# A change to a kernel

A Trainium2 kernel in Tile. Each change is traced through the code before it is run; then its result is given, and at the end why.

## The inputs

From the reference program:

~~~python
D_MODEL = 1024
BATCH = 1
SEQ = 512
DEPTH = 2
HEAD_DIM = 64
ROT_DIM = HEAD_DIM // 4
ROPE_THETA = 500000.0
NORM_EPS = 1e-6
Q_BLOCK = 128
D_FF = 2816
SB_HEADS = 4
NSA_HEADS = 8
NSA_GROUPS = 2
NSA_HPG = NSA_HEADS // NSA_GROUPS
NSA_CMP_LEN = 32
NSA_CMP_STRIDE = 16
NSA_CMP_HIDDEN = 2 * HEAD_DIM
NSA_SEL_LEN = 64
NSA_SEL_N = 16
NSA_WINDOW = 512
NSA_FORCED_SCORE = 1.0e4
DSA_HEADS = 4
DSA_IDX_HEADS = 8
DSA_IDX_DIM = 32
DSA_IDX_ROT = DSA_IDX_DIM // 4
DSA_TOPK = 256
SB_W = SB_HEADS * HEAD_DIM
NSA_QW = NSA_HEADS * HEAD_DIM
NSA_KVW = NSA_GROUPS * HEAD_DIM
DSA_QW = DSA_HEADS * HEAD_DIM
IN_WIDTHS = (SB_W, SB_W, SB_W,
             NSA_QW, NSA_KVW, NSA_KVW, NSA_KVW, NSA_KVW, NSA_KVW, NSA_KVW, 3 * NSA_HEADS,
             DSA_QW, HEAD_DIM, HEAD_DIM, DSA_IDX_HEADS * DSA_IDX_DIM, DSA_IDX_DIM, DSA_IDX_HEADS)
D_IN = sum(IN_WIDTHS)
DEPTH_2 = 1
HEADS_PER_GROUP = 8
DILATED_GROUPS = ((128, 1), (512, 4), (2048, 16))
N_GROUPS = len(DILATED_GROUPS)
def setup_inputs(seed=0):
    out = dict(first_inputs(seed))
    for name, value in second_inputs(seed + 1).items():
        if name != "x":
            out[name + "_2"] = value
    return out
def setup_inputs(seed=0):
    import zlib
    import numpy as np
    out = dict(_drawn_inputs(seed))
    spreads = {}
    factors = {'ffn1_norm': 2.922,
     'nsa_q_norm': 8.0,
     'nsa_k_norm': 8.0,
     'dsa_q_norm': 8.0,
     'dsa_k_norm': 8.0,
     'ffn2_norm': 4.012,
     'b_glu_2': 24.033,
     'b_conv_ln_2': 24.805,
     'rel_bias_table_2': 8.0,
     'g_pre_mix_2': 8.0,
     'b_dw_2': 31.689,
     'g_conv_ln_2': 8.0,
     'b_conv_out_2': 37.349,
     'g_post_mix_2': 8.0,
     'g_pre_ffn_2': 7.27,
     'g_post_ffn_2': 8.0}
    for name, (base, spread) in spreads.items():
        noise = np.random.default_rng([zlib.crc32(name.encode()), seed]).standard_normal(out[name].shape)
        drawn = base * np.exp(spread * noise) if base else spread * noise
        out[name] = jnp.asarray(drawn.astype(out[name].dtype))
    for name, factor in factors.items():
        out[name] = (out[name] * factor).astype(out[name].dtype)
    return out
~~~

## The kernel

This version passes the check below. Parts that the changes do not touch are left out, as marked.

~~~python
import contextlib
import math
import numpy as np
import concourse.bass as bass
import concourse.tile as tile
from concourse import mybir
F32 = mybir.dt.float32
F32R = mybir.dt.float32r
I32 = mybir.dt.int32
AF = mybir.ActivationFunctionType
ALU = mybir.AluOpType
AX = mybir.AxisListType
D = 1024
S = 512
DFF = 2816
NEG = -1.0e30
MARK = -3.0e38
UNIT = 1024
RING = 5
NST = 3
LOOK = 3
FSLOTS = 14
R_W = 0
R_O = R_W + RING * 2 * UNIT
R_QK = R_O + 8192
R_KD = R_QK + 4096
R_Q2 = R_KD + 1024
R_K4 = R_Q2 + 2048
R_KC = R_K4 + 512
R_CON = R_KC + 512
R_MG = R_QK
R_SIZE = R_CON + 512
C_ID, C_ONE, C_CM, C_CMP = 0, 128, 256, 768
C_RC, C_RS, C_IC, C_IS, C_CC, C_CS = 896, 960, 1024, 1056, 1088, 1104
C_SIZE = 1120
PAR = 640
A_ST = 0
A_C = A_ST + NST * UNIT
A_PA = A_C + C_SIZE
A_RB = A_PA + PAR
A_SM = A_RB + 512
A_X = A_SM + 336
A_Y = A_X + 4096
M = A_X
M_IQ = M
M_G1 = M_IQ + 1152
M_KR = M_G1 + 640
M_V = M_KR + 1024
M_SV = M_V + 1024
M_NQ = M_SV + 1024
M_SC = M_NQ + 2048
M_P = M_SC + 1152
M_PT = M_P + 2048
M_DQ = M_PT + 1024
A_SIZE = M_DQ + 1024 + 16
def rope_np(pos, rot):
    inv = np.power(np.float32(500000.0),
                   (-np.arange(0, rot, 2, dtype=np.float32) / np.float32(rot)).astype(np.float32)).astype(np.float32)
    ang = (pos.astype(np.float32)[:, None] * inv[None]).astype(np.float32)
    return np.cos(ang.astype(np.float64)).astype(np.float32), np.sin(ang.astype(np.float64)).astype(np.float32)
def const_f():
    c = np.zeros((128, C_SIZE), np.float32)
    p = np.arange(128)
    c[:, C_ID:C_ID + 128] = np.eye(128)
    c[:, C_ONE:C_ONE + 128] = 1.0
    c[:, C_CM + 384:C_CM + 512] = np.where(p[None, :] <= p[:, None], 0.0, NEG)
    for b in range(4):
        t = 128 * b + p
        e = 16 * np.arange(32) + 31
        c[:, C_CMP + 32 * b:C_CMP + 32 * b + 32] = np.where((e[None, :] <= t[:, None]) & (np.arange(32) < 31), 0.0, NEG)
        co, si = rope_np(t, 16)
        c[:, C_RC + 16 * b:C_RC + 16 * b + 16] = np.concatenate([co, co], 1)
        c[:, C_RS + 16 * b:C_RS + 16 * b + 16] = np.concatenate([-si, si], 1)
# ... lines 74 to 80 left out
def const_r():
    c = np.zeros((128, 512), np.float32)
    p = np.arange(128)
    c[:, 0:128] = np.where(p[:, None] >= p[None, :], -1.0, 0.0)
    c[:, 128:256] = -1.0
    c[:, 256:384] = np.eye(128)
    c[:, 384:512] = np.where(p[:, None] < p[None, :], 0.0, NEG)
    return c
class Bank:
    def __init__(self, t):
        self.t = t
class Build:
    def __init__(self, tc, ap, nunits):
        self.tc, self.nc, self.ap, self.nunits = tc, tc.nc, ap, nunits
        self.plan = []
        self.unit, self.upos = 0, 0
        self.prepped = 0
        self.dma_up = 0
        self.flags = set()
        self.bgq = []
        self.an = 0
        self.look = LOOK
    def r(self, off, n):
        return self.ar[:, off:off + n]
    def f(self, off, n):
        return self.af[:, off:off + n]
    def w_dma(self):
        u = self.dma_up
        if u < self.nunits:
            self.nc.sync.dma_start(self.f(A_ST + (u % NST) * UNIT, UNIT), self.ap["wst"][u])
            self.dma_up += 1
    def w_prep(self, upto):
        while self.prepped <= min(upto, self.nunits - 1):
            u = self.prepped
            st = self.f(A_ST + (u % NST) * UNIT, UNIT)
            o = R_W + (u % RING) * 2 * UNIT
            self.nc.scalar.activation(self.r(o, UNIT), st, AF.Copy)
            self.nc.vector.tensor_tensor(self.r(o + UNIT, UNIT), st, self.r(o, UNIT), op=ALU.subtract)
            self.prepped += 1
            self.w_dma()
    def w(self, key, n=128):
        if self.upos + n > UNIT:
            self.unit, self.upos = self.unit + 1, 0
        if self.upos == 0:
            assert self.unit < self.nunits
            self.w_prep(self.unit + self.look)
        o = R_W + (self.unit % RING) * 2 * UNIT + self.upos
        self.plan.append((self.unit, self.upos, key, n))
        self.upos += n
        return self.r(o, n), self.r(o + UNIT, n)
    def w_skip(self):
        if self.upos:
            self.unit, self.upos = self.unit + 1, 0
    def bank(self, ring):
        i = self.ring_pos.get(ring, 0)
        self.ring_pos[ring] = i + 1
        return self.pb[ring[i % len(ring)]]
    def mm3(self, out, w, a, start, stop, act_stationary=False):
        mm = self.nc.tensor.matmul
        if act_stationary:
            w, a = a, w
        mm(out, lhsT=w[0], rhs=a[0], start=start, stop=False, skip_group_check=True)
        mm(out, lhsT=w[0], rhs=a[1], start=False, stop=False, skip_group_check=True)
        mm(out, lhsT=w[1], rhs=a[0], start=False, stop=stop, skip_group_check=True)
    def split(self, hi, lo, src, scale=None):
        if scale is None:
            self.nc.scalar.activation(hi, src, AF.Copy)
            self.nc.vector.tensor_tensor(lo, src, hi, op=ALU.subtract)
        else:
            self.nc.scalar.activation(hi, src, AF.Copy, scale=scale)
            self.nc.vector.scalar_tensor_tensor(lo, src, scale, hi, op0=ALU.mult, op1=ALU.subtract)
    def h(self, k, sl=slice(None)):
        return self.ht[:, 512 * k:512 * k + 512][:, sl], self.ht[:, 4096 + 512 * k:4608 + 512 * k][:, sl]
    def x(self, k):
        return self.f(A_X + 512 * k, 512)
    def sq_acc(self, m, src, acc, tmps, apart=False):
        nc = self.nc
        if m == 0:
            nc.scalar.activation(acc, src, AF.Square)
        else:
            t = tmps[m % len(tmps)]
            nc.scalar.activation(t, src, AF.Square)
            if not (apart and m == 7):
                nc.gpsimd.tensor_tensor(acc, acc, t, op=ALU.add)
    def rsqrt(self, y, v, a, b, iters=3):
        nc = self.nc
        yi = y.bitcast(I32)
        nc.vector.tensor_scalar(yi, v.bitcast(I32), 1, None, op0=ALU.logical_shift_right)
        nc.vector.tensor_scalar(yi, yi, -1.0, float(0x5F3759DF), op0=ALU.mult, op1=ALU.add)
        for _ in range(iters):
            nc.vector.tensor_mul(a, y, v)
            nc.vector.scalar_tensor_tensor(b, a, -0.5, y, op0=ALU.mult, op1=ALU.mult)
            nc.vector.scalar_tensor_tensor(y, b, 1.5, y, op0=ALU.add, op1=ALU.mult)
    def stats_a(self, accs, ps, eps=1e-6, ts=range(4)):
# ... lines 175 to 186 left out
    def bcast(self, cols, dg, ps, out):
        nc = self.nc
        for t in range(cols.shape[-1]):
            nc.vector.tensor_scalar_mul(dg[:, 128 * t:128 * t + 128], self.f(A_C + C_ID, 128), cols[:, t:t + 1])
        nc.tensor.matmul(ps, lhsT=self.f(A_C + C_ONE, 128), rhs=dg, start=True, stop=True)
        nc.scalar.activation(out, ps, AF.Copy)
    def x_done(self, m, gain):
        hi, lo = self.h(m)
        x = self.x(m)
        g = gain[:, m:m + 1]
        self.nc.scalar.activation(hi, x, AF.Copy, scale=g)
        self.nc.vector.scalar_tensor_tensor(lo, x, g, hi, op0=ALU.mult, op1=ALU.subtract)
        self.sq_acc(m, x, self.acc, self.sqt)
    def gen_ffn(self, wgu, wdn, l, done, halves=None):
        nc = self.nc
        Y = A_Y
# ... lines 203 to 206 left out
        def fs(c):
            o = R_O + (c % FSLOTS) * 1024
            return self.r(o, 512), self.r(o + 512, 512)
        def gkey(c, up, k):
            return (wgu, l, np.arange(128 * k, 128 * k + 128), np.arange(128) + 128 * c + up * DFF)
        def evac(c, pg, pu):
            i = c % 2
            nc.vector.tensor_tensor(gs[i], pg, rb, op=ALU.mult)
            nc.scalar.activation(gs[i], gs[i], AF.Silu)
            nc.vector.tensor_tensor(gs[i], pu, gs[i], op=ALU.mult)
            hi, lo = fs(c)
            self.split(hi, lo, gs[i])
# ... lines 219 to 273 left out
    def ffn_add(self, gain, last=None):
        nc = self.nc
        def done(grp, m, ps, t, rb):
            x = self.x(m)
            nc.vector.tensor_tensor(t, ps, rb, op=ALU.mult)
            nc.vector.scalar_tensor_tensor(x, t, 0.5, x, op0=ALU.mult, op1=ALU.add)
            if grp == 1:
                if gain is None:
                    nc.gpsimd.dma_start(self.ap["out"][:, m, :], x)
                else:
                    self.x_done(m, gain)
        return done
    def drive(self, main, side=None):
        alive = True
        def step():
            nonlocal alive
            try:
                next(main)
            except StopIteration:
                alive = False
# ... lines 294 to 301 left out
    def behind(self, first, ins):
        if first is None:
            return ins
        self.tc.add_manual_dep(ins.ins, first.ins.name,
                               mybir.DependencyInfo(mybir.DependencyClass.NoSync, mybir.DependencyReason.DATA),
                               reason="opens the bank")
        return first
    @contextlib.contextmanager
    def late(self, by):
        tc = self.tc
        p = tc.cur_priority
        tc.cur_priority = max(0, p + by)
        yield
        tc.cur_priority = p
    def bg(self, n):
        for _ in range(n):
            if self.bgq:
                self.bgq.pop(0)()
    def gen_mix(self, l):
# ... lines 321 to 330 left out
        def cols(*names):
            return np.concatenate([w[n] for n in names])
        def group(cs, evac, first=False, banks=ring):
            n = len(cs)
            tl = []
# ... lines 336 to 358 left out
        def scaled(dst):
            def evac(t, ps):
                d = dst(t)
                nc.scalar.activation(d, ps[:, 0:d.free_size()], AF.Copy, scale=rc[:, t:t + 1])
            return evac
        def v4(o, n, i0=0, i1=None):
            return lambda t: self.f(o + t * n, n)[:, i0:i1]
        def tunit(name, cs, evac, ps=None):
            ps = ps or self.bank(ring)
            for k in range(8):
                self.mm3(ps, self.w((name, l, np.arange(128 * k, 128 * k + 128), cs)), self.h(k), k == 0, k == 7)
                yield
            with self.late(-5000):
                evac(ps)
        def tmp2(i, o):
            return self.f(o + (i % 2) * 512, 512)
        def tmp4(i):
            return self.f(M_NQ + (i % 4) * 512, 512)
        def ev1(t, ps):
            for o, n, p in ((M_IQ + t * 288, 288, 0), (M_G1 + t * 160, 160, 288)):
                nc.scalar.activation(self.f(o, n), ps[:, p:p + n], AF.Copy, scale=rc[:, t:t + 1])
# ... lines 380 to 384 left out
        def blk(kv, hl):
            return 1122 * (2 * kv + hl)
# ... lines 387 to 392 left out
            def evac(ps):
                t = tmp4(kv)
                nc.vector.tensor_tensor(t, ps, rb, op=ALU.mult)
                for g in range(2):
                    sl = slice(64 * g, 64 * g + 64)
                    o = 544 * g
                    self.split(stk[sl, blk(kv, 0) + o:blk(kv, 0) + o + 512],
                               stk[sl, blk(kv, 1) + o:blk(kv, 1) + o + 512], t[sl])
                b = stk[:, blk(kv, 0):blk(kv, 0) + 2244].rearrange("p (h n) -> p h n", h=2)
                nc.gpsimd.dma_start(b[64:128, :, 0:511], b[0:64, :, 1:512])
                nc.gpsimd.dma_start(b[0:64, :, 545:1057], b[64:128, :, 544:1056])
# ... lines 404 to 406 left out
        def ev_sb(i):
            def evac(ps):
                t = tmp4(2 + i)
                nc.vector.tensor_tensor(t, ps, rb, op=ALU.mult)
                self.split(self.r(R_QK + i * 1024, 512), self.r(R_QK + i * 1024 + 512, 512), t,
                           scale=0.125 if i < 2 else None)
            return evac
# ... lines 414 to 442 left out
                def evac(ps):
                    t = tmp2(n, M_IQ)
                    nc.vector.tensor_tensor(t, ps, rb, op=ALU.mult)
                    nc.gpsimd.dma_start(self.dr_g[m, :, br * 512:br * 512 + 512], t)
# ... lines 447 to 461 left out
    def merged(self, m):
        return self.mt[:, 512 * m:512 * m + 512]
    def h_tile(self, dtype=F32R):
        return self.hp.tile([128, 8192 if dtype == F32R else 4096], dtype, name="h", tag="h")
    def rope(self, x, co, si, h, tmp):
        nc = self.nc
        _, b, n, _ = x.shape
        t1 = tmp[:, 0:b * n * 2 * h].rearrange("p (b n e) -> p b n e", b=b, n=n)
        t2 = tmp[:, b * n * 2 * h:2 * b * n * 2 * h].rearrange("p (b n e) -> p b n e", b=b, n=n)
        def bc(a):
            return a[:, :, None, :].to_broadcast([a.shape[0], b, n, a.shape[-1]])
        nc.vector.tensor_tensor(t1, x[:, :, :, 0:2 * h], bc(co), op=ALU.mult)
        nc.vector.tensor_tensor(t2[:, :, :, 0:h], x[:, :, :, h:2 * h], bc(si[:, :, 0:h]), op=ALU.mult)
        nc.vector.tensor_tensor(t2[:, :, :, h:2 * h], x[:, :, :, 0:h], bc(si[:, :, h:2 * h]), op=ALU.mult)
        nc.vector.tensor_tensor(x[:, :, :, 0:2 * h], t1, t2, op=ALU.add)
    def norm_heads(self, x, nh, gain, sq, sm):
        nc = self.nc
        n = sm.free_size() // 4
        v, a, b, y = (sm[:, i * n:i * n + nh] for i in range(4))
        m = min(8, nh)
        for i in range(0, nh, m):
            s3 = sq[i // m % len(sq)].rearrange("p (h d) -> p h d", d=64)
            nc.scalar.activation(s3, x[:, i:i + m], AF.Square)
            nc.vector.tensor_reduce(v[:, i:i + m], s3, axis=AX.X, op=ALU.add)
        nc.vector.tensor_scalar(v, v, 1.0 / 64, 1e-6, op0=ALU.mult, op1=ALU.add)
        self.rsqrt(y, v, a, b)
        nc.vector.tensor_tensor(x, x, y[:, :, None].to_broadcast([y.shape[0], nh, 64]), op=ALU.mult)
        for xs, g in gain(x):
            nc.vector.tensor_tensor(xs, xs, g, op=ALU.mult)
    @staticmethod
    def one_gain(g):
        return lambda x: [(x, g[:, None, :].to_broadcast([g.shape[0], x.shape[1], 64]))]
    def tabs(self, o, n, b0=0, b1=4):
        return self.f(A_C + o, 4 * n).rearrange("p (b e) -> p b e", b=4)[:, b0:b1]
    def tpose_dup(self, ps, src, tmp, rep=2):
        _, n, d = src.shape
        t = tmp[:, 0:n * rep * d]
        self.nc.vector.tensor_copy(t.rearrange("p (n r d) -> p n r d", n=n, r=rep),
                                   src[:, :, None, :].to_broadcast([128, n, rep, d]))
        for i in range(n):
            self.nc.tensor.transpose(ps[:, 128 * i:128 * i + 128], t[:, 128 * i:128 * i + 128],
                                     self.f(A_C + C_ID, 128))
    def gen_idx(self, l):
        nc = self.nc
        iq = self.f(M_IQ, 1152).rearrange("p (b n e) -> p b n e", b=4, n=9)
        g1 = self.f(M_G1, 640).rearrange("p (b e) -> p b e", b=4)
        yield "idx"
# ... lines 509 to 514 left out
        for b in range(4):
# ... lines 516 to 520 left out
            for o in (32, 96):
                nc.vector.tensor_tensor(kb[o:o + 32], ps[o:o + 32, 0:128], kb[o:o + 32], op=ALU.subtract)
            for hh in range(2):
                ps = self.bank(tr)
                self.tpose_dup(ps, iq[:, b, 4 * hh:4 * hh + 4, :], self.f(M_PT + 512 * hh, 512), 4)
                q = q4[:, 512 * hh:512 * hh + 512]
                nc.scalar.activation(q, ps, AF.Copy)
                nc.vector.tensor_tensor(q[64:128], ps[64:128], q[64:128], op=ALU.subtract)
                yield
            if b == 0:
                continue
            n = 128 * (b + 1)
            sc = self.f(M_SC, 1152)[:, (0, 0, 256, 640)[b]:][:, 0:n]
            for hd in range(8):
                ps = self.bank(sring)
                nc.tensor.matmul(ps[:, 0:n], lhsT=q4[:, 128 * hd:128 * hd + 128], rhs=k4[:, 0:n], start=True, stop=True)
                t = self.f(M_P + 512 * (hd % 2), 512)[:, 0:n]
                nc.scalar.activation(t, ps[:, 0:n], AF.Relu)
                if hd == 0:
                    nc.vector.tensor_scalar_mul(sc, t, iw[:, b, 0:1])
                else:
                    nc.vector.scalar_tensor_tensor(sc, t, iw[:, b, hd:hd + 1], sc, op0=ALU.mult, op1=ALU.add)
                yield
            dg = sc[:, n - 128:n]
            nc.vector.tensor_tensor(dg, dg, self.f(A_C + C_CM + 384, 128), op=ALU.add)
        def rnd(b):
            n = 128 * (b + 1)
            sc = self.f(M_SC, 1152)[:, (0, 0, 256, 640)[b]:][:, 0:n]
            mx = self.f(A_SM + 16 + 8 * b, 8)
            def go():
                with self.late(500):
                    self.behind(self.anchor, nc.vector.max(mx, sc))
                    nc.vector.match_replace(sc, mx, sc, MARK)
            def fin():
                nc.vector.tensor_scalar(sc, sc, MARK, NEG, op0=ALU.not_equal, op1=ALU.mult)
            return go, fin
        fs = [rnd(b) for b in (1, 2, 3)]
        for _ in range(16):
            for go, _f in fs:
                self.bgq.append(go)
        for _, fin in fs:
            self.bgq.append(fin)
        dk = g1[:, :, 32:96]
        par = self.f(A_PA, PAR)
        self.norm_heads(dk, 4, self.one_gain(par[:, 80 + 320:80 + 384]), [self.f(M_P + 1024, 256)], self.f(A_SM + 48, 16))
        self.rope(dk[:, :, None, :], self.tabs(C_RC, 16), self.tabs(C_RS, 16), 8, self.f(M_P + 1280, 256))
        ps = self.bank(tr)
        self.tpose_dup(ps, dk, self.f(M_P + 1536, 512))
        self.split(self.r(R_KD, 512), self.r(R_KD + 512, 512), ps)
        ng = g1[:, :, 8:32]
# ... lines 571 to 574 left out
    def gen_cmp(self, l):
# ... lines 576 to 579 left out
        for kv in range(2):
# ... lines 581 to 586 left out
            nc.vector.tensor_tensor(e, e, u[:, 0:64], op=ALU.mult)
            hs.append(e)
        ps = self.bank(tr)
        par = self.f(A_PA, PAR)
# ... lines 591 to 597 left out
        for g in range(2):
            sl = slice(32 * g, 32 * g + 32)
            nc.scalar.activation(vc[sl, 64 * g:64 * g + 64], ps[sl, 64:128], AF.Copy)
        r3 = raw[:, None, :]
        self.norm_heads(r3, 1, self.one_gain(par[0:64, 80 + 64:80 + 128]), [self.f(M_P + 1728, 64)[0:64]],
# ... lines 603 to 605 left out
        ps = self.bank(tr)
# ... lines 607 to 610 left out
        yield
    def sb_pair(self, hp):
        nc = self.nc
        mm = nc.tensor.matmul
        con = self.r(R_CON, 512)
        tri, neg, idr, msk = (con[:, 128 * i:128 * i + 128] for i in range(4))
# ... lines 617 to 619 left out
        ob = self.pb[7]
        rs = [slice(64 * u, 64 * u + 64) for u in range(2)]
        def qk(i, hl):
            return self.r(R_QK + i * 1024 + 512 * hl, 512)
        spv = [[[self.r(R_O + (1024, 5120)[u] + 1280 * hl + sp_o[j], 512 - 128 * j) for hl in range(2)] for j in range(4)]
               for u in range(2)]
        for j in (3, 2, 1, 0):
            n = 512 - 128 * j
            ks = slice(128 * j, 128 * j + 128)
            z = [self.bank(zr)[:, 0:n] for u in range(2)]
            t = [self.f(M_P + 1024 * u + (512, 0, 384, 640)[j], n) for u in range(2)]
            for i, (lk, lq) in enumerate(((0, 0), (0, 1), (1, 0))):
                for u in range(2):
                    mm(z[u], lhsT=qk(2 + hp, lk)[rs[u], ks], rhs=qk(hp, lq)[rs[u], 128 * j:512], start=i == 0, stop=False,
                       skip_group_check=True)
            for u in range(2):
                mm(z[u][:, 0:128], lhsT=idr, rhs=msk, start=False, stop=True, skip_group_check=True)
            for u in range(2):
                nc.scalar.activation(t[u], z[u], AF.Abs)
                nc.scalar.activation(t[u], t[u], AF.Exp, scale=-1.0)
                nc.scalar.activation(t[u], t[u], AF.Ln, bias=1.0)
                nc.vector.scalar_tensor_tensor(t[u], z[u], 0.0, t[u], op0=ALU.max, op1=ALU.add)
                self.split(spv[u][j][0], spv[u][j][1], t[u])
                for hl in range(2):
                    for jj in (3, 2, 1):
                        if jj > j:
                            nn = 512 - 128 * jj
                            mm(z[u][:, n - nn:n], lhsT=neg, rhs=spv[u][jj][hl], start=False, stop=True, skip_group_check=True)
                for hl in range(2):
                    mm(z[u], lhsT=tri, rhs=spv[u][j][hl], start=False, stop=True, skip_group_check=True)
                nc.scalar.activation(t[u], z[u], AF.Exp)
            for u in range(2):
                mm(ob[rs[u], 128 * j:512], lhsT=sv[:, j, 2 * hp + u, :], rhs=t[u], start=(j == 3), stop=(j == 0),
                   skip_group_check=True)
        self.split(self.r(R_O + 512 * hp, 512), self.r(R_O + 4096 + 512 * hp, 512), ob)
    def attn_pair(self, q, k, mask, n, gate, v, out, first):
        nc = self.nc
        mm = nc.tensor.matmul
        i = self.an
        self.an += 1
        P = [self.f(self.p_ring[i % len(self.p_ring)] + n * u, n) for u in range(2)]
        sm = self.f(A_SM + 224 + 8 * (i % 4), 8)
        nm, den, cf = sm[:, 0:2], sm[:, 2:4], sm[:, 4:6]
        share = n <= 256
        opens = None
        for u in range(2):
            if u == 0 or not share:
                bank = self.bank(self.rings[0])
                opens = None
            ps = bank[:, n * u * share:n * u * share + n]
            for l in range(2):
                opens = self.behind(opens, mm(ps, lhsT=q[u], rhs=k[u][l][:, 0:n], start=opens is None, stop=l == 1,
                                              skip_group_check=True))
            nc.vector.tensor_tensor_reduce(P[u], ps, mask, -0.125, 3.0e38, op0=ALU.add, op1=ALU.min,
                                           accum_out=nm[:, u:u + 1])
            nc.scalar.activation(P[u], P[u], AF.Exp, scale=-1.0, bias=nm[:, u:u + 1], accum_out=den[:, u:u + 1])
        nc.vector.reciprocal(cf, den)
        if gate is not None:
            nc.vector.tensor_tensor(cf, cf, gate, op=ALU.mult)
        pts = []
        for u in range(2):
            self.anchor = nc.vector.tensor_scalar_mul(P[u], P[u], cf[:, u:u + 1])
            if u == 0 or not share:
                bank = self.bank(self.rings[1])
                both = self.f(self.t_ring[i % len(self.t_ring)], 2 * n)
            pt = bank[:, n * u * share:n * u * share + n]
            for j in range(n // 128):
                nc.tensor.transpose(pt[:, 128 * j:128 * j + 128], P[u][:, 128 * j:128 * j + 128], self.f(A_C + C_ID, 128))
            pts.append(both[:, n * u:n * u + n])
            if share and u == 0:
                continue
            dst, src = (both[:, 0:2 * n], bank[:, 0:2 * n]) if share else (pts[u], pt)
            nc.scalar.activation(dst, src, AF.Copy)
        for j in range(n // 128):
            for u in range(2):
                first[u] = self.behind(first[u], mm(out[64 * u:64 * u + 64], lhsT=v[u][:, j, :],
                                                    rhs=pts[u][:, 128 * j:128 * j + 128], start=first[u] is None, stop=True,
                                                    skip_group_check=True))
    def q2_prep(self, b, src, nh):
        nc = self.nc
        q2 = self.r(R_Q2 + 1024 * (b % 2), 1024)[:, 0:128 * nh]
        for hh in range(0, nh, 4):
            ps = self.bank((5, 6))
            self.tpose_dup(ps, src[:, hh:hh + 4, :], self.f(M_KR, 512))
            q = q2[:, 128 * hh:128 * hh + 512]
            nc.scalar.activation(q, ps, AF.Copy)
            nc.vector.tensor_tensor(q[64:128], ps[64:128], q[64:128], op=ALU.subtract)
        return q2
    def k_prep(self):
        kr = self.f(M_KR, 1024).rearrange("p (b n d) -> p b n d", b=4, n=4)
        par = self.f(A_PA, PAR)
        sq = [self.f(M_PT + 512 * i, 512) for i in range(2)]
        def gain(x):
            return [(kr[:, :, 2 * s:2 * s + 2], par[:, None, None, 208 + 64 * s:272 + 64 * s].to_broadcast([128, 4, 2, 64]))
                    for s in range(2)]
        self.norm_heads(self.f(M_KR, 1024).rearrange("p (n d) -> p n d", d=64), 16, gain, sq, self.f(A_SM + 256, 64))
        self.rope(kr, self.tabs(C_RC, 16), self.tabs(C_RS, 16), 8, self.f(M_PT, 512))
    def k_tpose(self, s):
        kr = self.f(M_KR, 1024).rearrange("p (b n d) -> p b n d", b=4, n=4)
        for n in (2 * s, 2 * s + 1):
            ps = self.bank((5, 6))
            self.tpose_dup(ps, kr[:, :, n, :], self.f(M_PT + 512 * (n % 2), 512))
            self.split(self.r(R_QK + 512 * n, 512), self.r(R_QK + 2048 + 512 * n, 512), ps)
    def q_prep(self, o, nh, g, sm):
        self.norm_heads(self.f(o, 256 * nh).rearrange("p (n d) -> p n d", d=64), 4 * nh,
                        self.one_gain(self.f(A_PA, PAR)[:, g:g + 64]), [self.f(M_PT + 512 * i, 512) for i in range(2)], sm)
        self.rope(self.f(o, 256 * nh).rearrange("p (b n d) -> p b n d", b=4, n=nh), self.tabs(C_RC, 16),
                  self.tabs(C_RS, 16), 8, self.f(M_PT, 128 * nh))
    def gen_nsa(self, l):
        nc = self.nc
        mm = nc.tensor.matmul
        q4 = self.f(M_NQ, 2048).rearrange("p (b n d) -> p b n d", b=4, n=8)
        vc = self.f(A_SM + 96, 128)[0:64]
        V = self.f(M_V, 1024).rearrange("p (j s g d) -> p j s g d", j=4, s=2, g=2)
        gt = self.f(M_G1, 640).rearrange("p (b e) -> p b e", b=4)[:, :, 8:32].rearrange("p b (h s) -> p b h s", s=3)
        ob = self.pb[7]
        def prep(b):
# ... lines 737 to 739 left out
            kc = self.r(R_KC, 128).rearrange("p (l g c) -> p l g c", l=2, g=2)
            for hh in range(4):
                for g in range(2):
                    q = q2[:, 128 * (4 * g + hh):128 * (4 * g + hh) + 128]
                    mm(p5[:, :, hh, g], lhsT=q, rhs=kc[:, :, g], start=True, stop=True, skip_group_check=True)
            pc = self.f(M_KR + 512, 256)
            pc3 = pc.rearrange("p (h c) -> p h c", c=32)
            sm = self.f(A_SM + 64, 32)
            mx, dn = sm[:, 0:8], sm[:, 8:16]
            cmk = self.f(A_C + C_CMP + 32 * b, 32)[:, None, :].to_broadcast([128, 8, 32])
            nc.vector.tensor_tensor(pc3, ps[:, 0:256].rearrange("p (h c) -> p h c", c=32), cmk, op=ALU.add)
            nc.vector.tensor_tensor(pc, pc, ps[:, 256:512], op=ALU.add)
            nc.vector.tensor_reduce(mx, pc3, axis=AX.X, op=ALU.max)
            nc.vector.tensor_scalar_max(mx, mx, -1.0e28)
            nc.vector.tensor_tensor(pc3, pc3, mx[:, :, None].to_broadcast([128, 8, 32]), op=ALU.subtract)
            nc.scalar.activation(pc, pc, AF.Exp, scale=0.125)
            nc.vector.tensor_reduce(dn, pc3, axis=AX.X, op=ALU.add)
            nc.vector.tensor_scalar_max(dn, dn, 0.5)
            nc.vector.reciprocal(dn, dn)
            nc.vector.tensor_tensor(dn.rearrange("p (h g) -> p h g", g=2), dn.rearrange("p (h g) -> p h g", g=2),
                                    gt[:, b, :, 0].rearrange("p (g h) -> p h g", g=2), op=ALU.mult)
            nc.vector.tensor_tensor(pc3, pc3, dn[:, :, None].to_broadcast([128, 8, 32]), op=ALU.mult)
            pt = self.bank((5, 6))
            for hh in range(4):
                nc.tensor.transpose(pt[0:64, 128 * hh:128 * hh + 128], pc[:, 64 * hh:64 * hh + 64], self.f(A_C + C_ID, 128))
            pts = self.f(M_KR, 512)[0:64]
            nc.scalar.activation(pts, pt[0:64], AF.Copy)
            return q2, pts
        nxt = prep(0)
        for b in range(4):
            q2, pts = nxt
            n = 128 * (b + 1)
            first = [None, None]
            p = [M_P + 2 * n * i for i in range(1024 // n)]
            t = [o + 2 * n * i for i in range(512 // n) for o in (M_PT, M_SV)]
            self.p_ring = (p, p, p + [M_NQ], p + [M_NQ])[b][:4]
            self.t_ring = (t, t, t, t + [M_NQ + 1024])[b][:4]
            for g in range(2):
                first[g] = mm(ob[64 * g:64 * g + 64], lhsT=vc[:, 64 * g:64 * g + 64], rhs=pts, start=True, stop=True,
                              skip_group_check=True)
            for s in range(2):
                k = [[self.r(R_QK + 2048 * hl + 512 * (2 * s + g), 512) for hl in range(2)] for g in range(2)]
                for hh in range(4):
                    self.attn_pair([q2[:, 128 * (4 * g + hh):128 * (4 * g + hh) + 128] for g in range(2)], k,
                                   self.f(A_C + C_CM, 512)[:, 512 - n:512], n,
                                   gt[:, b, :, 1 + s].rearrange("p (g h) -> p h g", g=2)[:, hh],
                                   [V[:, :, s, g, :] for g in range(2)], ob[:, 128 * hh:128 * hh + 128], first)
                    self.bg(2)
                    if s == 1 and hh == 1:
                        nxt = prep(b + 1) if b < 3 else self.d_prep(0)
            o = self.r(R_O, 8192).rearrange("p (l c t) -> p l c t", l=2, c=8)[:, :, 2:6, 128 * b:128 * b + 128]
            self.split(o[:, 0], o[:, 1], ob.rearrange("p (c t) -> p c t", c=4))
        return nxt
    def d_prep(self, b):
        return self.q2_prep(b, self.f(M_DQ, 1024).rearrange("p (b n d) -> p b n d", b=4, n=4)[:, b], 4)
    def gen_dsa(self, l, nxt):
        while self.bgq:
            self.bgq.pop(0)()
        g1 = self.f(M_G1, 640).rearrange("p (b e) -> p b e", b=4)
        ob = self.pb[7]
        for b in range(4):
            q2 = nxt
            n = 128 * (b + 1)
            if b:
                mask = self.f(M_SC, 1152)[:, (0, 0, 256, 640)[b]:][:, 0:n]
            else:
                mask = self.f(A_C + C_CM + 384, 128)
            first = [None, None]
            for i in range(2):
                self.attn_pair([q2[:, 128 * (2 * u + i):128 * (2 * u + i) + 128] for u in range(2)],
                               [[self.r(R_KD + 512 * hl, 512) for hl in range(2)]] * 2, mask, n, None,
                               [g1[:, :, 96:160]] * 2, ob[:, 128 * i:128 * i + 128], first)
                if i == 0 and b < 3:
                    nxt = self.d_prep(b + 1)
            o = self.r(R_O, 8192).rearrange("p (l c t) -> p l c t", l=2, c=8)[:, :, 6:8, 128 * b:128 * b + 128]
            self.split(o[:, 0], o[:, 1], ob[:, 0:256].rearrange("p (c t) -> p c t", c=2))
    def gen_side(self, l):
        yield from self.gen_idx(l)
        yield from self.gen_cmp(l)
        yield "sb"
        self.sb_pair(0)
        yield "k"
        self.k_prep()
        self.k_tpose(0)
        yield "nq"
        self.q_prep(M_NQ, 8, 80, self.f(M_IQ + 1024, 128))
        self.sb_pair(1)
        self.k_tpose(1)
        yield "dq"
        self.q_prep(M_DQ, 4, 80 + 256, self.f(A_SM + 256, 64))
        self.rings = ((2, 3, 4), (5, 6))
        nxt = self.gen_nsa(l)
        self.gen_dsa(l, nxt)
    def gen_merge(self, l, gain):
        nc = self.nc
        ring = tuple(range(8))
        perm = {"w_br_b": [np.concatenate([np.arange(64) + 64 * i, np.arange(64) + 64 * (4 + i)]) for i in range(4)],
                "w_br_c": [np.concatenate([np.arange(64) + 64 * i, np.arange(64) + 64 * (2 + i)]) for i in range(2)]}
        chunk0 = {"w_br_b": 2, "w_br_c": 6}
        A = A_Y + 1536
        gt = [self.f(A + 1024 * i, 1024) for i in range(3)]
        tm = [self.f(A + 3072 + 512 * i, 512) for i in range(4)]
        for m in range(8):
            g = gt[m % 3]
            nc.gpsimd.dma_start(g, self.dr_g[m, :, 512:1536])
            if m == 2:
                nc.gpsimd.dma_start(self.f(A_X, 4096), self.dr_x)
            nc.scalar.activation(g, g, AF.Tanh, scale=0.5)
            t0 = self.merged(m)
            for i, br in enumerate(("w_br_b", "w_br_c")):
                ps = self.bank(ring)
                nk = len(perm[br])
                for k in range(nk):
                    o = 512 * (chunk0[br] + k)
                    self.mm3(ps, self.w((br, l, perm[br][k], np.arange(128) + 128 * m)),
                             (self.r(R_O + o, 512), self.r(R_O + 4096 + o, 512)), k == 0, k == nk - 1)
                    yield
                t1 = tm[(2 * m + i) % 4]
                nc.vector.scalar_tensor_tensor(t1, g[:, 512 * i:512 * i + 512], 1.0, ps, op0=ALU.add, op1=ALU.mult)
                nc.gpsimd.tensor_tensor(t0, t0, t1, op=ALU.add)
            self.split(self.r(R_MG + 512 * m, 512), self.r(R_MG + 4096 + 512 * m, 512), t0, scale=0.5)
        self.ht = self.h_tile()
        order = [(m, k) for m in range(2) for k in range(7)] + [(0, 7), (1, 7)]
        order += [(m, k) for m in range(2, 8) for k in range(8)]
        ps = {}
        for m, k in order:
            if k == 0:
                ps[m] = self.bank(ring)
            self.mm3(ps[m], self.w(("w_out", l, np.arange(128 * k, 128 * k + 128), np.arange(128) + 128 * m)),
                     (self.r(R_MG + 512 * k, 512), self.r(R_MG + 4096 + 512 * k, 512)), k == 0, k == 7)
            yield
            if k == 7:
                x = self.x(m)
                nc.vector.tensor_tensor(x, x, ps[m], op=ALU.add)
                if gain is None:
                    nc.gpsimd.dma_start(self.ap["out"][:, m, :], x)
                else:
                    self.x_done(m, gain)
# ... lines 878 to 892 left out
    def gen_mix2(self):
# ... lines 894 to 900 left out
        def like(a, g):
            if g == 1:
                return a.rearrange("p (c m) -> p c m", c=4)
            if g == 2:
                return a.rearrange("p (q m c) -> p q m c", q=4, c=4)
            return a
        self.un = 0
        def unit(col, evac, pre=None):
            self.un += 1
            ps = self.pb[7] if self.un == 3 else self.bank(ring)
            for k in range(8):
                self.mm3(ps, self.w(("w_in_2", 0, np.arange(128 * k, 128 * k + 128), np.arange(128) + col)), self.h(k),
                         k == 0, k == 7)
                yield
            evac(ps)
        def tmp():
            self.tn += 1
            return self.f(M2["T"] + 512 * (self.tn % 4), 512)
        self.tn = 0
        bh = par[:, 248:264]
        self.first = True
        def qkv(hp, kind, g):
            def evac(ps):
                if self.first:
# ... lines 925 to 945 left out
            def evg(ps):
                nc.vector.tensor_tensor(tg, ps, rb, op=ALU.mult)
                nc.scalar.activation(tg, tg, AF.Tanh, scale=0.5, bias=bh[:, 8 + c:9 + c])
            def evu(ps):
                nc.vector.tensor_tensor(tu, ps, rb, op=ALU.mult)
                nc.scalar.activation(tu, tu, AF.Identity, scale=0.5, bias=bh[:, c:c + 1])
                u = self.f(M2["U"] + 542 * (c % 2), 542)
                nc.vector.scalar_tensor_tensor(u[:, 30:542], tg, 1.0, tu, op0=ALU.add, op1=ALU.mult)
                self.conv(c, u)
            yield from unit(4608 + 1024 + 128 * c, evg)
            yield from unit(4608 + 128 * c, evu)
        def gate(m, i):
            def evz(ps):
                t = tmp()
                nc.vector.tensor_tensor(t, ps, rb, op=ALU.mult)
                nc.scalar.activation(t, t, AF.Tanh, scale=0.5)
                nc.gpsimd.dma_start(self.dr_g[m, :, 512 * i:512 * i + 512], t)
            yield from unit(6656 + 1024 * i + 128 * m, evz)
# ... lines 964 to 966 left out
        for i, u in enumerate(units):
# ... lines 968 to 971 left out
            yield from u
    def qk2(self, hp, kind, g):
        return R_O + 4096 + 2048 * ((3 * hp + g) % 6) + 1024 * kind
    def conv(self, c, u):
# ... lines 976 to 981 left out
            def go():
                with self.late(500):
                    run()
            def run():
                if j == 0:
                    nc.vector.tensor_scalar(a, u[:, 0:512], w[:, 0:1], par[:, 264 + c:265 + c], op0=ALU.mult, op1=ALU.add)
                else:
                    nc.vector.scalar_tensor_tensor(a, u[:, j:j + 512], w[:, j:j + 1], a, op0=ALU.mult, op1=ALU.add)
                if j == 30:
                    nc.gpsimd.dma_start(self.dr_c[c], a)
                    if c == 0:
                        nc.gpsimd.tensor_copy(sa, a)
                    else:
                        nc.gpsimd.tensor_tensor(sa, sa, a, op=ALU.add)
# ... lines 996 to 998 left out
    def gen_attn2(self):
        nc = self.nc
        mm = nc.tensor.matmul
# ... lines 1002 to 1004 left out
        P = self.f(M2["P"], 3840).rearrange("p (u n) -> p u n", u=2)
        st = self.f(A_SM + 16, 48)
        s5 = st.rearrange("p (g b k u) -> p g b k u", g=3, b=4, k=2)
        X = self.f(A_SM + 64, 144)
# ... lines 1009 to 1012 left out
        cf = wk[:, 48:72].rearrange("p (l u) -> p l u", u=2)
        def poff(g, b):
            if g == 0:
                return (0, 128, 384, 640)[b], (128 if b == 0 else 256)
            return 896 + 512 * (g - 1) + 128 * b, 128
        def load_bias(hp):
            bt = self.f(M2["B"], 1024)
            for g in range(3):
                n = 256 if g == 0 else 128
                o = (0, 512, 768)[g]
                src = self.dr_b[g]
                ap = bass.AP(tensor=src.tensor, offset=src.offset + 128 * 384 * 2 * hp + 127,
                             ap=[[383, 128], [128 * 384, 2], [1, n]])
                nc.gpsimd.dma_start(bt[:, o:o + 2 * n].rearrange("p (u n) -> p u n", u=2), ap)
        def tok(g):
            d = self.dr_s
            return [bass.AP(tensor=d.tensor, offset=d.offset + o, ap=ap) for o, ap in (
                [(0, [[12, 128], [1536, 4], [1, 12]])], [(0, [[48, 128], [12, 4], [1, 12]])],
                [(192 * 8 * 0 + 0, [[192, 32], [12, 4], [48, 4], [1, 12]])])[g]]
        load_bias(0)
        for hp in range(4):
# ... lines 1034 to 1093 left out
            V = []
# ... lines 1095 to 1156 left out
        mu, rs = self.f(o, 512), self.f(o + 512, 512)
# ... lines 1158 to 1163 left out
        ps = self.pb[5]
# ... lines 1165 to 1180 left out
    def y2(self, c):
        o = R_O + 8192 + 1024 * c
        return self.r(o, 512), self.r(o + 512, 512)
    def post(self, y, next_gain, rb, ts=range(4), pool=()):
        nc = self.nc
        ring = tuple(range(8))
        ps = self.bank(ring)
        sl = slice(128 * ts[0], 128 * ts[-1] + 128)
        c = self.stats_a((self.acc, self.sqt[1]), ps, ts=ts)
        rb = rb[:, sl]
        self.bcast(c, self.f(A_Y + 512, 512)[:, sl], ps[:, sl], rb)
        keep = self.tc.keep_in_program_order
        y = [a[:, sl] for a in y]
        def mul(m):
            keep(eng(m).tensor_tensor(y[m], y[m], rb, op=ALU.mult))
        def eng(m):
            return nc.gpsimd if m in pool else nc.vector
        mul(0)
        for m in range(8):
            if m < 7:
                mul(m + 1)
            x = self.x(m)[:, sl]
            keep(eng(m).tensor_tensor(x, x, y[m], op=ALU.add))
            if next_gain is None:
                nc.sync.dma_start(self.ap["out"][:, m, sl], x)
            else:
                self.x_done(m, next_gain)
# ... lines 1208 to 1236 left out
        ps = {}
# ... lines 1238 to 1245 left out
                self.sq_acc(m, y[m], self.acc, self.sqt, apart=True)
                nc.scalar.activation(y[m], y[m], AF.Copy, scale=gains[:, 56 + m:57 + m])
        self.post(y, gains[:, 64:72], self.f(A_RB, 512))
    def ffn_post(self, gain):
        nc = self.nc
        y = [self.f(A_Y + 3584 + 512 * m, 512) for m in range(8)]
        def done(grp, m, ps, t, rb, sl=slice(0, 512)):
            ym = y[m][:, sl]
            nc.vector.tensor_tensor(ym if grp == 0 else t, ps, rb[:, sl], op=ALU.mult)
            if grp == 1:
                nc.vector.tensor_tensor(ym, ym, t, op=ALU.add)
                self.sq_acc(m, ym, self.acc[:, sl], [a[:, sl] for a in self.sqt], apart=True)
                nc.scalar.activation(ym, ym, AF.Copy, scale=gain[:, m:m + 1])
        def half(i):
            self.post(y, None, self.f(A_Y + 1536, 512), range(2 * i, 2 * i + 2), ((1, 2, 4, 5, 7), (2, 5))[i])
        return done, half
    def run(self, upto=99, start=0):
        tc, nc, ap = self.tc, self.nc, self.ap
        with tc.tile_pool(name="sb", bufs=1) as sb, tc.tile_pool(name="hp", bufs=1) as self.hp, \
                tc.tile_pool(name="ps", bufs=1, space=bass.MemoryType.PSUM) as pp, \
                tc.tile_pool(name="dr", bufs=1, space=bass.MemoryType.DRAM) as dr:
            self.dr = dr
            self.ar = sb.tile([128, R_SIZE], F32R, name="ar")
            self.ht = self.h_tile()
            self.af = sb.tile([128, A_SIZE], F32, name="af")
            self.pb = [pp.tile([128, 512], F32, name=f"pb{i}") for i in range(8)]
            self.ring_pos = {}
            self.acc = self.f(A_Y, 512)
            self.sqt = [self.f(A_Y + 512 + 512 * i, 512) for i in range(2)]
            self.dr_x = dr.tile([128, 4096], F32, name="dr_x")
            self.dr_b = dr.tile([3, 8, 128, 384], F32, name="dr_b")
            self.dr_r = dr.tile([3, 8, 384], F32, name="dr_r")
            self.dr_c = dr.tile([8, 128, 512], F32, name="dr_c")
            self.dr_s = dr.tile([512, 12], F32, name="dr_s")
            self.m2 = {}
            self.ptn = 0
            self.first = True
            self.dr_g = dr.tile([8, 128, 1536], F32, name="dr_g")
            par = self.f(A_PA, PAR)
            nc.scalar.dma_start(par[:, 0:80], ap["gains"])
            nc.scalar.dma_start(par[:, 80:PAR], ap["par"][0])
            for k in range(8):
                nc.gpsimd.dma_start(self.x(k), ap["x"][:, k, :])
            for _ in range(NST):
                self.w_dma()
            nc.scalar.dma_start(self.f(A_C, C_SIZE), ap["cf"])
            self.w_prep(0)
            for k in range(8):
# ... lines 1294 to 1297 left out
            for l in range(2 if start == 0 else 0):
                g = par[:, 24 * l:24 * l + 24]
                nxt = par[:, 24 * l + 24:24 * l + 32]
                stage += 1
                self.drive(self.gen_ffn("ffn1_w_gu", "ffn1_w_down", l, self.ffn_add(None if upto == stage else g[:, 8:16])))
# ... lines 1303 to 1314 left out
                stage += 1
                self.drive(self.gen_ffn("ffn2_w_gu", "ffn2_w_down", l, self.ffn_add(None if upto == stage else nxt)))
                if upto == stage:
                    return
# ... lines 1319 to 1322 left out
            for n, sz in (("U", 1088), ("A", 1024), ("S", 512), ("P", 3840), ("B", 1024), ("V", 1536), ("PT", 1024), ("T", 2048)):
                self.m2[n] = o
                o += sz
            assert o <= A_SIZE
            if start:
                self.bias_rows()
# ... lines 1329 to 1332 left out
def pack_weights(plan, nunits, inputs):
    out = np.zeros((nunits, 128, UNIT), np.float32)
    for u, pos, (name, l, rows, cols), n in plan:
        out[u, :, pos:pos + n] = inputs[name][l][rows[:, None], cols[None, :]]
    return out
def tile_t(v):
    v = np.asarray(v, np.float32).reshape(-1, 8, 128)
    return np.ascontiguousarray(v.transpose(2, 0, 1).reshape(128, -1))
# ... lines 1341 to 1358 left out
def gains_array(inp):
    v = [inp[n][l] for l in range(2) for n in ("ffn1_norm", "mix_norm", "ffn2_norm")]
    v += [inp[n][0] for n in ("g_pre_mix_2", "g_post_mix_2", "g_pre_ffn_2", "g_post_ffn_2")]
    return np.concatenate([tile_t(a) for a in v], 1)
# ... lines 1363 to 1377 left out
TCKW = {"schedule_with_timeline_sim": True}
N_UNITS = 550
def kernel(**inputs):
# ... lines 1381 to 1393 left out
    ap = {n: nc.dram_tensor(n, a.shape, F32, kind="ExternalInput").ap() for n, a in arrays.items()}
    ap["out"] = nc.dram_tensor("out", (128, 8, S), F32, kind="ExternalOutput").ap()
# ... lines 1396 to 1404 left out
~~~

## The check

Each version is built for the chip and then run in the instruction-level simulator with its race detector on. The run must end, and the outputs must be finite and agree with the reference within bounds. A version can fail by a data race, a semaphore race, a deadlock, NaN or inf, wrong values, a read of memory that it has not written, or a refusal by the build. The simulator fills memory that was never written with NaN and refuses most reads of bytes that still belong to an earlier tile. Tile gives a tile its slot at its first write; tiles of one tag take their slots in the order in which the code first writes them, while other ready work may be reordered; a deadlock over slots is found when the kernel is built.

## Change 1, to the kernel above

~~~diff
--- before.py
+++ after.py
@@ -549,7 +549,7 @@
             mx = self.f(A_SM + 16 + 8 * b, 8)
             def go():
                 with self.late(500):
-                    self.behind(self.anchor, nc.vector.max(mx, sc))
+                    nc.vector.max(mx, sc)
                     nc.vector.match_replace(sc, mx, sc, MARK)
             def fin():
                 nc.vector.tensor_scalar(sc, sc, MARK, NEG, op0=ALU.not_equal, op1=ALU.mult)
@@ -662,14 +662,19 @@
         nm, den, cf = sm[:, 0:2], sm[:, 2:4], sm[:, 4:6]
         share = n <= 256
         opens = None
+        z = []
         for u in range(2):
             if u == 0 or not share:
                 bank = self.bank(self.rings[0])
                 opens = None
-            ps = bank[:, n * u * share:n * u * share + n]
-            for l in range(2):
-                opens = self.behind(opens, mm(ps, lhsT=q[u], rhs=k[u][l][:, 0:n], start=opens is None, stop=l == 1,
-                                              skip_group_check=True))
+            z.append(bank[:, n * u * share:n * u * share + n])
+            opens = self.behind(opens, mm(z[u], lhsT=q[u], rhs=k[u][0][:, 0:n], start=opens is None, stop=False,
+                                          skip_group_check=True))
+        for u in range(2):
+            rs = slice(64 * u, 64 * u + 64)
+            mm(z[u], lhsT=q[u][rs], rhs=k[u][1][rs, 0:n], start=False, stop=True, skip_group_check=True)
+        for u in range(2):
+            ps = z[u]
             nc.vector.tensor_tensor_reduce(P[u], ps, mask, -0.125, 3.0e38, op0=ALU.add, op1=ALU.min,
                                            accum_out=nm[:, u:u + 1])
             nc.scalar.activation(P[u], P[u], AF.Exp, scale=-1.0, bias=nm[:, u:u + 1], accum_out=den[:, u:u + 1])
@@ -678,7 +683,7 @@
             nc.vector.tensor_tensor(cf, cf, gate, op=ALU.mult)
         pts = []
         for u in range(2):
-            self.anchor = nc.vector.tensor_scalar_mul(P[u], P[u], cf[:, u:u + 1])
+            nc.vector.tensor_scalar_mul(P[u], P[u], cf[:, u:u + 1])
             if u == 0 or not share:
                 bank = self.bank(self.rings[1])
                 both = self.f(self.t_ring[i % len(self.t_ring)], 2 * n)
@@ -703,7 +708,10 @@
             self.tpose_dup(ps, src[:, hh:hh + 4, :], self.f(M_KR, 512))
             q = q2[:, 128 * hh:128 * hh + 512]
             nc.scalar.activation(q, ps, AF.Copy)
-            nc.vector.tensor_tensor(q[64:128], ps[64:128], q[64:128], op=ALU.subtract)
+            for c, top in ((0, 0), (256, 1)) if nh == 4 else ((0, hh // 4),):
+                sl = slice(c, c + 64 * nh)
+                rs = slice(0, 64) if top else slice(64, 128)
+                nc.vector.tensor_tensor(q[rs, sl], ps[rs, sl], q[rs, sl], op=ALU.subtract)
         return q2
     def k_prep(self):
         kr = self.f(M_KR, 1024).rearrange("p (b n d) -> p b n d", b=4, n=4)
@@ -770,9 +778,12 @@
             q2, pts = nxt
             n = 128 * (b + 1)
             first = [None, None]
+            if b == 3:
+                yield "gates"
+                self.rings = ((2, 3, 4), (5, 6, 0, 1))
             p = [M_P + 2 * n * i for i in range(1024 // n)]
             t = [o + 2 * n * i for i in range(512 // n) for o in (M_PT, M_SV)]
-            self.p_ring = (p, p, p + [M_NQ], p + [M_NQ])[b][:4]
+            self.p_ring = (p, p, p + [M_NQ], p + [M_NQ, M_IQ])[b][:4]
             self.t_ring = (t, t, t, t + [M_NQ + 1024])[b][:4]
             for g in range(2):
                 first[g] = mm(ob[64 * g:64 * g + 64], lhsT=vc[:, 64 * g:64 * g + 64], rhs=pts, start=True, stop=True,
@@ -828,7 +839,7 @@
         yield "dq"
         self.q_prep(M_DQ, 4, 80 + 256, self.f(A_SM + 256, 64))
         self.rings = ((2, 3, 4), (5, 6))
-        nxt = self.gen_nsa(l)
+        nxt = yield from self.gen_nsa(l)
         self.gen_dsa(l, nxt)
     def gen_merge(self, l, gain):
         nc = self.nc
~~~

### Trace

1. The diff, hunk by hunk.
- `rnd.go`: drops the NoSync edge from `nc.vector.max(mx, sc)` to `self.anchor`; touches `mx`, `sc` in `af`.
- `attn_pair`, scores: four matmuls regrouped into two 128-row "hi" matmuls, then two 64-row "lo" matmuls on partitions `64*u:64*u+64`; outputs `z[u]` in banks of `rings[0]` = (2, 3, 4).
- `attn_pair`: `self.anchor` is no longer assigned.
- `q2_prep`: the subtract that forms q-lo lands in the top or bottom half of `q2`, chosen per head.
- `gen_nsa`: at b == 3 yields "gates", widens `rings[1]` to banks (5, 6, 0, 1), adds `M_IQ` to `p_ring`.
- `gen_side`: `yield from self.gen_nsa(l)`.

2. Removed anchor. The edge was `DependencyClass.NoSync`, an ordering hint with no semaphore. `max` reads `sc` and writes `mx`; `match_replace(sc, mx, sc, MARK)` reads both. These stay data dependencies that Tile tracks. No printed line still reads `self.anchor`. Only scheduling moves.

3. Layout of `q2`. `tpose_dup` with `rep=2` puts each head's 64 dims on partitions 0:64 and again on 64:128, 128 columns per head. `activation(q, ps, AF.Copy)` writes hi on both halves.
- nh = 8: the tuple is `((0, hh // 4),)`, `sl = 0:512`. hh = 0 (heads 0–3): top = 0, lo on 64:128. hh = 4 (heads 4–7): top = 1, lo on 0:64.
- nh = 4: `(0, 0)` gives columns 0:256 (heads 0, 1), lo on 64:128; `(256, 1)` gives columns 256:512 (heads 2, 3), lo on 0:64.
- Callers: `gen_nsa` passes head `4*g + hh` as `q[g]`, `gen_dsa` passes head `2*u + i` as `q[u]`. So `q[0]` is [hi; lo] and `q[1]` is [lo; hi] in both.
The subtract has one PSUM input and one SBUF input, both starting at the same partition, 0 or 64. Legal in either form.

4. Are the scores still right? `k[u][0]` and `k[u][1]` come from `split` of a `tpose_dup` result, so both halves hold the same k. First matmul: (q_hi + q_lo)·k_hi whichever half holds lo. Second: u = 0 takes rows 0:64 of `q[0]`, which is hi; u = 1 takes rows 64:128 of `q[1]`, which is hi. The sum is q·k_hi + q_hi·k_lo; only lo·lo is dropped, the same term `mm3` drops. The compressed branch `mm(p5[:, :, hh, g], lhsT=q, rhs=kc[:, :, g], ...)` uses all 128 rows; the lines that write `kc` are left out. The arithmetic of the printed lines holds.

5. Accumulation flags, first trip: b = 0, n = 128, `share` true. One bank, say 2; `z[0]` = columns 0:128, `z[1]` = 128:256.
- A: `z[0]`, 128 rows, `start=True`, becomes `opens`.
- B: `z[1]`, 128 rows, `start=False`, edge behind A; finds its bits cleared by A and overwrites.
- C: `z[0]`, rows 0:64, accumulates after A (same bytes).
- D: `z[1]`, rows 64:128, accumulates after B.
One `start` per bank, disjoint columns: the values would be right if the writes do not collide.

6. Do C and D share a bank from different row tiles? C's `lhsT=q[0][0:64]` and `rhs=k[0][1][0:64, 0:128]` start at partition 0; D's start at partition 64. The Trainium skill, "TensorE: Matmul & The Clock Gate", states that a matmul's row tile follows the start partition of its operands and that matmuls in distinct row groups run concurrently; matmuls start and finish in program order, but that does not keep them from overlapping. Both outputs cover all 128 partitions, since `lhsT` has 128 columns, so every quadrant of bank 2 is written by both. The Trainium skill, "PSUM — Partial Sum Buffer", states that different row tiles may not access one bank at the same time, that software must synchronise them, and that such writes into one bank and quadrant were measured to raise the collision error.
What orders C and D? They write disjoint columns, so no data dependency joins them. `behind` is not applied to them, and it adds only a NoSync edge. Tile gives two TensorE instructions on one bank queue order only, with no semaphore. The loop `for u in range(2): mm(z[u], lhsT=q[u][rs], ...)` issues them back to back. Should the scheduler interleave as A, C, B, D, still no semaphore separates C from D. Nothing in the printed code synchronises the pair: this is a PSUM bank conflict.

7. Other trips. b = 1, n = 256: `share` true, `z[0]` = 0:256, `z[1]` = 256:512 of one bank, same conflict. b = 2 (n = 384) and b = 3 (n = 512): `share` false, each u takes its own bank, consecutive entries of (2, 3, 4), so C and D are apart. `gen_dsa` repeats the conflict at b = 0 and 1. `sb_pair`, the other printed user of 64-row tiles, takes `self.bank(zr)` per u, a separate bank for each row tile, which is the form the shared case lacks. The final `mm(out[64*u:64*u+64], ...)` pair differs by column tile with full rows and is unchanged.

8. Readers after the regroup. `tensor_tensor_reduce(P[0], z[0], ...)` on VectorE now follows all four matmuls in trace order; Tile serialises a two-engine pair on one bank tile. This closes.

9. The "gates" yield. `drive` (lines 294–301) and the yields of `gen_mix` are left out, so how the label is matched and who uses banks 0 and 1 then cannot be read. The yield comes at b == 3, after the b = 0 instructions were traced. All eight `pb` tiles are allocated once, so no slot wait arises. The new tuple starts its own `ring_pos` at 0, while `q2_prep` still draws from (5, 6); overlaps are on tracked tiles, and in `attn_pair` each `pt` is copied out before the next `bank` call of another pair.

10. `M_IQ` in `p_ring`. At b = 3, n = 512: `p` = [M_P, M_P+1024], plus `M_NQ`, `M_IQ`; each entry spans 1024. `M_IQ` has 1152 (`M_G1 = M_IQ + 1152`), so it fits, and `q_prep`'s scratch at `M_IQ + 1024` is untouched. `t_ring` uses `M_NQ + 1024`, disjoint. `P` is written by `tensor_tensor_reduce` before any read. `tmp2(n, M_IQ)` in the gate evacuation uses the same bytes, each written then sent by DMA; Tile orders those by trace order. `gen_dsa` keeps this ring with 2n ≤ 1024. No space grows.

11. `yield from` returns `nxt` to `gen_side` as before; `gen_dsa` gets the `d_prep(0)` result.

12. Weighing. Layouts, flags and the new ring entry close. The label handling and `kc` rest on lines left out. The one fault shown by printed lines is step 6: two 64-row matmuls from row tiles 0 and 64 writing one PSUM bank with no semaphore between them, present on every schedule and first met in the first `attn_pair` of layer 0 (b = 0, n = 128). It should be reported as a PSUM bank conflict before any output is compared; a refusal at build time is the lesser alternative.

Verdict before the run: it fails with a data race (chance of passing: 22 in 100).

### Result

The version failed with a data race.

~~~text
PsumBankConflict: PSUM bank conflict (core 0): PE WRITE(pb3_72) and the earlier PE WRITE(pb3_72) both use PSUM bank 3, partitions 0-31, and nothing orders them: the earlier instruction is PE instruction #2759 and engine PE is only synchronized with PE instructions through #2737. PSUM collision: two Tensor Engine matmuls from different row tiles (stationary operands at SBUF partitions 0 and 64, tiling mode 64x128) write the same PSUM bank quadrant (partitions 0-127 and 0-127) without ordering. The PE array runs different row tiles of one tiling mode concurrently; on trn2 this is NRT error 1004 (PSUM_COLLISION) at 4 or more fp32 columns per matmul and silently wrong sums at 1-2 columns.
Prior Instruction I-3828 :  PE Matmult out=[dt.float32@pb3_72_set:[[512, 128], [1, 128]]] in=[dt.float32r@ar_66_set+20480:[[27136, 64], [1, 128]], dt.float32r@ar_66_set+23552:[[27136, 64], [1, 128]]] start_tensor_calc=False stop_tensor_calc=True tile_size=(64, 128) tile_position=(0, 0) 
Current Instruction I-3829 :  PE Matmult out=[dt.float32@pb3_72_set+128:[[512, 128], [1, 128]]] in=[dt.float32r@ar_66_set+1757696:[[27136, 64], [1, 128]], dt.float32r@ar_66_set+1760768:[[27136, 64], [1, 128]]] start_tensor_calc=False stop_tensor_calc=True tile_size=(64, 128) tile_position=(64, 0)  update:S[PE_49]+=3
~~~

## Trying a fix

Step 6 found this fault. I-3828 is its C (row tile 0, `pb3_72` columns 0:128), I-3829 its D (row tile 64, columns 128:256). A repair must separate row tiles by bank, as `sb_pair` does; this one patch in `attn_pair` covers `gen_nsa` and `gen_dsa`.

~~~diff
--- before.py
+++ after.py
@@ -662,13 +662,8 @@
         nm, den, cf = sm[:, 0:2], sm[:, 2:4], sm[:, 4:6]
         share = n <= 256
-        opens = None
         z = []
         for u in range(2):
-            if u == 0 or not share:
-                bank = self.bank(self.rings[0])
-                opens = None
-            z.append(bank[:, n * u * share:n * u * share + n])
-            opens = self.behind(opens, mm(z[u], lhsT=q[u], rhs=k[u][0][:, 0:n], start=opens is None, stop=False,
-                                          skip_group_check=True))
+            z.append(self.bank(self.rings[0])[:, 0:n])
+            mm(z[u], lhsT=q[u], rhs=k[u][0][:, 0:n], start=True, stop=False, skip_group_check=True)
         for u in range(2):
             rs = slice(64 * u, 64 * u + 64)
~~~

Consecutive entries of (2, 3, 4) are distinct banks, so each score bank sees 64-row matmuls of one row tile only per pair. Before a bank is reused, its new matmul overwrites columns from 0 and waits for the reduce that read them. Each bank has its own `start`, and the probability transposes still share. No storage grows. What remains is the left-out handling of "gates": banks 0 and 1 or the `M_IQ` ring entry could clash with the main stream, though the patch leaves that unchanged. Chance of passing: 82 in 100.

The patched version passed the check.

The pass confirms that separate score banks clear the conflict reported at n = 128, and no conflict was reported at n = 256 either; the patched version was not run on a chip. The sentence before the run that a repair must separate the row tiles by bank is too strict: a semaphore wait that orders D after the completion of C would also keep the rule. The patch cures the fault and keeps the 64-row matmuls. It gives up packing two scores into one bank, so a pair with `share` true takes two of the three score banks. No other printed place needs mending. The hunks passed together; none was tested alone.

## Why change 1 failed

The deciding rule is in the Trainium skill, "PSUM — Partial Sum Buffer": different row tiles may not write one bank and quadrant together, and software must synchronise them. With 128 columns per matmul, a chip would raise error 1004 too. Before the change, every score matmul took all 128 rows of `q[u]` and `k[u][l]`, so one row tile wrote the shared bank and queue order was enough.

The trace in hindsight. Step 6 decided it; bank 2 was an example, the bank reported is 3.

One remark in step 7 is false: `sb_pair` is not the only other printed user of 64-row operands, since `gen_nsa` multiplies `vc[:, 64 * g:64 * g + 64]` by `pts`, both on partitions 0:64. Both values of `g` start at partition 0, so they share one row tile, and the conclusion stands.

Steps 4 (`kc`), 7 (`zr`) and 9 (`drive`, the "gates" label) rested on left-out lines. The patched version keeps the `q2` layout, the removed anchor, the "gates" yield, the wider ring, `M_IQ` in `p_ring` and the `yield from`, and it passed. Steps 2, 3, 4, 9, 10 and 11 agree with that run, though it tested none of them alone. The n = 256 conflict of step 7 was never reached: the failing run stopped at n = 128, and the patch removes both.

To carry over. When a change slices matmul operands to fewer than 128 partitions so that they start at different partitions, list the PSUM bank of each output on every trip, the trips that pack two outputs into one bank included. Disjoint columns and program order do not separate two row tiles of one tiling mode that write the same bank and quadrant.
